# A change to a kernel

A Trainium2 kernel in raw Bass. Each change is traced through the code before it is run; then its result is given, and at the end why.

## The inputs

From the reference program:

~~~python
D_MODEL = 1024
BATCH = 1
SEQ = 512
DEPTH = 1
HEAD_DIM = 64
A_HEADS = 4
A_VDIM = 2 * HEAD_DIM
B_HEADS = 8
B_KV_HEADS = 2
B_GROUP = B_HEADS // B_KV_HEADS
A_OUT = A_HEADS * A_VDIM
B_OUT = B_HEADS * HEAD_DIM
D_MIX = A_OUT + B_OUT
A_QK = A_HEADS * 2 * HEAD_DIM
B_Q = B_HEADS * HEAD_DIM
B_KV = B_KV_HEADS * HEAD_DIM
SPLITS = (A_QK, A_QK, A_OUT, B_Q, B_KV, B_KV)
D_IN_PROJ = sum(SPLITS)
Q_BLOCK = 128
GRID_W = 64
ROPE_THETA = 10000.0
EPS = 1e-6
N_EXPERTS = 32
TOP_K = 4
D_EXPERT = 1024
SWIGLU_LIMIT = 7.0
SWIGLU_ALPHA = 1.702
MOE_BLOCK = 256
kernel_name = "hymba_diffattn_axialgqa_moe_encoder"
_drawn_inputs = setup_inputs
def setup_inputs(seed: int = 0) -> dict:
    key = jax.random.key(seed)
    ks = jax.random.split(key, 24)
    f = jnp.float32
    def nrm(k, shape, scale):
        return jax.random.normal(k, shape, f) * scale
    def gain(k, shape):
        return 1.0 + 0.02 * jax.random.normal(k, shape, f)
    L = DEPTH
    return {
        "x": jax.random.normal(ks[0], (BATCH, SEQ, D_MODEL), f),
        "norm1_g": gain(ks[1], (L, D_MODEL)),
        "w_in": nrm(ks[2], (L, D_MODEL, D_IN_PROJ), D_MODEL ** -0.5),
        "a_qnorm_g": gain(ks[3], (L, HEAD_DIM)),
        "a_knorm_g": gain(ks[4], (L, HEAD_DIM)),
        "a_lq1": nrm(ks[5], (L, HEAD_DIM), 0.1),
        "a_lk1": nrm(ks[6], (L, HEAD_DIM), 0.1),
        "a_lq2": nrm(ks[7], (L, HEAD_DIM), 0.1),
        "a_lk2": nrm(ks[8], (L, HEAD_DIM), 0.1),
        "a_subln_g": gain(ks[9], (L, A_VDIM)),
        "b_qnorm_g": gain(ks[10], (L, HEAD_DIM)),
        "b_knorm_g": gain(ks[11], (L, HEAD_DIM)),
        "w_out": nrm(ks[12], (L, D_MIX, D_MODEL), D_MIX ** -0.5),
        "norm2_g": gain(ks[13], (L, D_MODEL)),
        "router_w": nrm(ks[14], (L, D_MODEL, N_EXPERTS), D_MODEL ** -0.5),
        "router_b": nrm(ks[15], (L, N_EXPERTS), 0.01),
        "w_gate": nrm(ks[16], (L, N_EXPERTS, D_MODEL, D_EXPERT), D_MODEL ** -0.5),
        "b_gate": nrm(ks[17], (L, N_EXPERTS, D_EXPERT), 0.01),
        "w_up": nrm(ks[18], (L, N_EXPERTS, D_MODEL, D_EXPERT), D_MODEL ** -0.5),
        "b_up": nrm(ks[19], (L, N_EXPERTS, D_EXPERT), 0.01),
        "w_down": nrm(ks[20], (L, N_EXPERTS, D_EXPERT, D_MODEL), D_EXPERT ** -0.5),
        "b_down": nrm(ks[21], (L, N_EXPERTS, D_MODEL), 0.01),
    }
def setup_inputs(seed=0):
    import zlib
    import numpy as np
    out = dict(_drawn_inputs(seed))
    spreads = {}
    factors = {'a_lq1': 98.944,
     'b_qnorm_g': 8.0,
     'b_knorm_g': 6.511,
     'b_gate': 8.0,
     'b_up': 23.065,
     'b_down': 8.0,
     'a_knorm_g': 3.071,
     'router_b': 2.729}
    for name, (base, spread) in spreads.items():
        noise = np.random.default_rng([zlib.crc32(name.encode()), seed]).standard_normal(out[name].shape)
        drawn = base * np.exp(spread * noise) if base else spread * noise
        out[name] = __import__('jax').numpy.asarray(drawn.astype(out[name].dtype))
    for name, factor in factors.items():
        out[name] = (out[name] * factor).astype(out[name].dtype)
    return out
~~~

## The kernel

This version passes the check below. Parts that the changes do not touch are left out, as marked.

~~~python
from contextlib import ExitStack
import numpy as np
import concourse.bass as bass
from concourse import mybir
F32 = mybir.dt.float32
F32R = mybir.dt.float32r
I32 = mybir.dt.int32
U32 = mybir.dt.uint32
ALU = mybir.AluOpType
ACT = mybir.ActivationFunctionType
AX = mybir.AxisListType
P = 128
SEQ = 512
D = 1024
T = SEQ // P
C = D // P
HD = 64
NQK = 26
NCH = NQK // 2
VW = 640
WIN = 2304
PAIRS = 8
NU = T * PAIRS
EPS = 1e-6
LAM_INIT = 0.2
SCALE = HD ** -0.5
E = 32
TOPK = 4
SLOTS = 96
OVER = SEQ * TOPK // SLOTS
NB = E + OVER + 3
NX = NB - E
NTHR = (SEQ - 1) // SLOTS
FAR = 4096.0
LIMIT = 7.0
ALPHA = 1.702
HALF = D // 2
UNITS = 2 * C
RING = 4
ROWS = SEQ + SLOTS
K_ID, K_TRI, K_ONE, K_SLOT, K_BIDX, K_E32, K_THR, K_CUM, K_SPARE = (
    0, 128, 256, 384, 480, 480 + NX, 512 + NX, 520 + NX, 584 + NX)
K_HALF = K_SPARE + 1
K_W = K_HALF + 1
C_G1, C_G2, C_RW = 0, C, 2 * C
C_W = C_RW + C * E
V_GAIN, V_LAM, V_SUB = 0, 4 * HD, 8 * HD
V_W = V_SUB + 128
# ... lines 49 to 61 left out
    def freqs(dim):
        return np.float32(10000.0) ** (-(np.arange(0, dim, 2, dtype=np.float32) / np.float32(dim)))
# ... lines 64 to 78 left out
def encoder_layer(nc, x, w_in, w_out, w_gate, w_up, w_down, b_down, router_b,
                  consts, rope_c, slot_c, cols_c, bias_c, vecs_c, out, h2_rows):
    with ExitStack() as ctx:
        def sb(name, shape, dt=F32):
            return ctx.enter_context(nc.sbuf_tensor(name, shape, dt))
        def sem(name):
            return ctx.enter_context(nc.semaphore(name))
        bank = [ctx.enter_context(nc.psum_tensor(f"bank{i}", [P, 512], F32)) for i in range(8)]
        W = sb("weights", [P, 3 * C * D])
# ... lines 88 to 102 left out
        GT = sb("GT", [E, P])
# ... lines 104 to 111 left out
        CS = C * SLOTS
# ... lines 113 to 115 left out
        def late(n, parts=P):
            taken[0] += n
            assert taken[0] <= NCH * SEQ
            return region4[0:parts, taken[0] - n:taken[0]]
# ... lines 120 to 133 left out
        V = sb("V", [P, T, VW])
# ... lines 135 to 141 left out
        K = sb("K", [P, K_W])
# ... lines 143 to 165 left out
        M = sb("M", [P, T, E])
        R = sb("R", [P, T, E, 3])
# ... lines 168 to 173 left out
        gnow = sb("gnow", [SLOTS, 1])
        ident = K[:, K_ID:K_ID + P]
        gain = vecs[:, V_GAIN:V_GAIN + 4 * HD].rearrange("p (n d) -> p n d", n=4)
        lamv = vecs[:, V_LAM:V_LAM + 4 * HD].rearrange("p (n d) -> p n d", n=4)
# ... lines 178 to 201 left out
        lg_done, lg_read, nv_ready, e4_ready, route_ready = (
            sem("lg_done"), sem("lg_read"), sem("nv_ready"), sem("e4_ready"), sem("route_ready"))
        rank_done, pos_ready, GT_tr, GT_ready, bd_done, acc_ready, acc_stored = (
            sem("rank_done"), sem("pos_ready"), sem("GT_tr"), sem("GT_ready"), sem("bd_done"), sem("acc_ready"),
            sem("acc_stored"))
        cnt_done, nbc_ready, cum_done, table_ready = (
# ... lines 208 to 220 left out
        NCONST = 4
        ORDER = [(t, g) for t in range(T) for g in ((0, 1, 3, 4, 2) if t < T - 2 else (0, 1, 3, 4))] + [(T - 2, 2), (T - 1, 2)]
        def before(t, g):
            return max(i + 1 for i, (_, h) in enumerate(ORDER[:ORDER.index((t, g))]) if h == g)
        EARLY = {1: 0, 5: 5, 7: 7}
        LATE = {1: 1, 2: 2, 3: 3, 4: 4, 5: 6, 7: 8}
        NEXT = {0: 9, 1: 10}
        STEPS = 11
        TAIL = [(T - 2, 9), (T - 2, 10), (T - 1, 1), (T - 1, 3), (T - 1, 4), (T - 1, 5), (T - 1, 6)]
        def steps_beside(n, late):
            t, p = divmod(n, PAIRS)
            if n == NU - 2:
                return [(T - 1, 2 if late else 0)]
            if late:
                return [(t - 1, LATE[p])] if t >= 1 and p in LATE else []
            last = [(t - 2, NEXT[p])] if t >= 2 and p in NEXT else []
            return last + ([(t - 1, EARLY[p])] if t >= 1 and p in EARLY else [])
        def h2_bank(t, k):
            return bank[7] if t < T - 1 or k == 4 else bank[3]
        def bd_bank(t, k):
            return bank[7] if t < T - 1 else bank[2 + k - 9]
        h2_dram = h2_rows
        block = ctx.enter_context(nc.Block())
        def psum_pair(b, n):
            return [bank[b + i][:, 0:4 * n].rearrange("p (c s) -> p c s", c=4) for i in range(2)]
# ... lines 246 to 263 left out
            def load(dst, src, e, j, arrived):
                s = src[e, 2 * j * P:(2 * j + 2) * P, :] if isinstance(e, int) else \
                    src[bass.ds(e, 1), 2 * j * P:(2 * j + 2) * P, :].rearrange("a r n -> (a r) n")
                sp.dma_start(dst[:, 2 * j:2 * j + 2, :], s.rearrange("(c p) n -> p c n", p=P)).then_inc(arrived[j], 16)
# ... lines 268 to 288 left out
            def gate_in(b, e):
                for j in range(C // 2):
                    sp.wait_ge(gate_used, (b - 1) * C + 2 * j + 2)
                    load(wg, w_gate, e, j, wg_in)
            def up_in(b, e):
                for j in range(C // 2):
                    sp.wait_ge(up_used, (b - 1) * C + 2 * j + 2)
                    load(wu, w_up, e, j, wu_in)
            def down_in(b, e):
                for j in range(C // 2):
                    sp.wait_ge(lo_ready, (b - 1) * UNITS + RING * j + RING)
                    load(wd, w_down, e, j, wd_in)
# ... lines 301 to 313 left out
        def _(pe):
            mm, tr = nc.tensor.matmul, nc.tensor.transpose
            pe.wait_ge(K_in, 16)
            for u in range(2 * T):
# ... lines 318 to 321 left out
                for j in range(4):
                    last = tr(bank[5 + u % 3][:, j * P:(j + 1) * P], xres[:, t, (4 * h + j) * P:(4 * h + j + 1) * P], ident)
                last.then_inc(xT_tr, 1)
            def proj(t, g, c):
                n0, n1 = 512 * g, min(512 * g + 512, WIN)
                last = mm(bank[g][:, 0:n1 - n0], xT[:, c, t * P:(t + 1) * P], w_in_sb[:, c, n0:n1],
                          start=(c == 0), stop=(c == C - 1))
                if c == C - 1:
                    last.then_inc(proj_done, 1)
            def qk_transposes(t):
                pe.wait_ge(qk_rope, t + 1)
                for k in range(4):
                    w = 4 * t + k
                    pe.wait_ge(xT_ready, 2 * T)
                    if w >= 3:
                        pe.wait_ge(qkT_ready, w - 2)
                    for j in range(4 * k, min(4 * k + 4, NCH)):
                        last = tr(bank[5 + w % 3][:, (j % 4) * P:(j % 4 + 1) * P],
                                  qk[t % 2][:, 2 * j:2 * j + 2, :].rearrange("p a d -> p (a d)"), ident)
                    last.then_inc(qkT_tr, 1)
            for c in range(C):
# ... lines 343 to 354 left out
            def scores(n):
                qt, p = divmod(n, PAIRS)
                if n >= 2:
                    pe.wait_ge(exp_done, 2 * n - 2)
                kc = 4 + p if p < 4 else 12
                qc = p if p < 4 else 8 + p - 4
                for m in range(2):
                    r = slice(HD * m, HD * m + HD)
                    last = mm(bank[2 * (n % 2) + m][:, :], qkT[r, qc, qt * P:(qt + 1) * P], qkT[r, kc, :],
                              start=True, stop=True)
                last.then_inc(sc_done, 1)
            def p_transposes(n):
                qt, p = divmod(n, PAIRS)
                if n >= 1:
                    pe.wait_ge(pT_act, n)
                if p < 4:
                    if qt >= 1:
                        pe.wait_ge(pT_dve, 4 * qt)
                    pe.wait_ge(comb_done, 4 * qt + p + 1)
                else:
                    pe.wait_ge(exp_done, 2 * n + 2)
                    if n % PAIRS >= 5 or qt >= 1:
                        pe.wait_ge(pT_dve, 4 * qt + p - 4)
                for m in range(1 if p < 4 else 2):
                    for j in range(4):
                        last = tr(bank[4 + m][:, j * P:(j + 1) * P], prob[:, n % 3, m, j * P:(j + 1) * P], ident)
                last.then_inc(pT_tr, 1)
            def pv(n):
                qt, p = divmod(n, PAIRS)
                pe.wait_ge(pT_act, n + 1)
                o = bank[6][:, (n % 4) * P:(n % 4 + 1) * P]
                if p < 4:
                    if p >= 1:
                        pe.wait_ge(oA_out, 4 * qt + p)
                    elif qt >= 1:
                        pe.wait_ge(oB_out, 4 * qt)
                    for j in range(4):
                        last = mm(o, probT[:, n % 2, 0, j, :], V[:, j, p * P:(p + 1) * P], start=(j == 0), stop=(j == 3))
                else:
                    pe.wait_ge(pT_dve, 4 * qt + p - 3)
                    if p == 4:
                        pe.wait_ge(oA_out, 4 * qt + 4)
                    else:
                        pe.wait_ge(oB_out, 4 * qt + p - 4)
                    for m in range(2):
                        for j in range(4):
                            last = mm(o[:, m * HD:(m + 1) * HD], probT[:, n % 2, m, j, :],
                                      V[:, j, 512 + m * HD:512 + (m + 1) * HD], start=(j == 0), stop=(j == 3))
                last.then_inc(pv_done, 1)
            def after(t, k):
                b7 = bank[7]
                if k == 0:
                    pe.wait_ge(o_ready, 2 * t + 1)
                    if t == 0:
                        pe.wait_ge(qkT_ready, 4 * T)
                    elif t < T - 1:
                        pe.wait_ge(acc_ready, 2 * t)
                    else:
                        pe.wait_ge(nv_ready, t)
                elif k == 1:
                    pe.wait_ge(o_ready, 2 * t + 2)
                    if t == T - 1:
                        pe.wait_ge(acc_ready, 2 * t)
                    pe.wait_ge(oT_ready, 2 * t + 1)
                if k < 2:
                    for j in range(4):
                        last = tr(b7[:, j * P:(j + 1) * P], o_nat[:, t, (4 * k + j) * P:(4 * k + j + 1) * P], ident)
                    last.then_inc(oT_tr, 1)
                elif k < 4 and t == T - 1:
                    pe.wait_ge(oT_ready, 2 * t + k - 1)
                    for h in range(2):
                        for c in range(4 * (k - 2), 4 * (k - 2) + 4):
                            last = mm(bank[h][:, :], oT[:, t % 2, c, :], w_out_sb[:, c, h * 512:(h + 1) * 512],
                                      start=(c == 0), stop=(c == C - 1))
                        if k == 3:
                            last.then_inc(op_done, 1)
                elif k < 4:
                    pe.wait_ge(oT_ready, 2 * t + 2)
                    pe.wait_ge(wout_in, 16)
                    if k == 3:
                        pe.wait_ge(res_ready, 2 * t + 1)
                    for c in range(C):
                        last = mm(b7[:, :], oT[:, t % 2, c, :], w_out_sb[:, c, (k - 2) * 512:(k - 1) * 512],
                                  start=(c == 0), stop=(c == C - 1))
                    last.then_inc(op_done, 1)
                elif k < 6:
                    pe.wait_ge(h2_ready, t + 1)
                    if k == 4:
                        pe.wait_ge(res_ready, 2 * t + 2)
                    elif t < T - 1:
                        pe.wait_ge(h2T_ready, 2 * t + 1)
                    for j in range(4):
                        last = tr(h2_bank(t, k)[:, j * P:(j + 1) * P], o_nat[:, t, (4 * (k - 4) + j) * P:(4 * (k - 4) + j + 1) * P], ident)
                    last.then_inc(h2T_tr, 1)
                elif k == 6:
                    pe.wait_ge(h2T_ready, 2 * t + 2)
                    for c in range(C):
                        mm(b7[:, 0:E], h2T[:, c, :], rw[:, c, :], start=(c == 0), stop=False)
                    pe.wait_ge(const_in, 16 * NCONST)
                    mm(b7[:, 0:E], K[0:1, K_ONE:K_ONE + P], rb[:, :], start=False, stop=True).then_inc(lg_done, 1)
                elif k == 7:
                    pe.wait_ge(nv_ready, t + 1)
                    for s in range(t):
                        mm(b7[:, 0:E], K[:, K_ONE:K_ONE + P], M[:, s, :], start=(s == 0), stop=False)
                    pe.wait_ge(route_ready, t + 1)
                    mm(b7[:, 0:E], K[:, K_TRI:K_TRI + P], M[:, t, :], start=(t == 0), stop=True).then_inc(rank_done, 1)
                elif k == 8:
                    pe.wait_ge(pos_ready, t + 1)
                    tr(b7[0:E, P:2 * P], R[:, t, :, 1], ident).then_inc(GT_tr, 1)
                else:
                    pe.wait_ge(GT_ready, t + 1)
                    pe.wait_ge(bd_in, 16)
                    if k == 10 and t < T - 1:
                        pe.wait_ge(acc_ready, 2 * t + 1)
                    mm(bd_bank(t, k)[:, :], GT[:, :], bd[:, (k - 9) * 512:(k - 8) * 512], start=True, stop=True).then_inc(bd_done, 1)
            pe.wait_ge(qkT_ready, 4 * T)
            pe.wait_ge(proj_out, 5 * T)
            scores(0)
            scores(1)
            for n in range(NU):
                if n + 2 < NU:
                    scores(n + 2)
                for t, k in steps_beside(n, False):
                    after(t, k)
                p_transposes(n)
                if n >= 1:
                    pv(n - 1)
                for t, k in steps_beside(n, True):
                    after(t, k)
            pv(NU - 1)
            for t, k in TAIL:
                after(t, k)
            after(T - 1, 7)
            for t in range(T):
                last = mm(bank[4][0:E, 0:1], M[:, t, :], K[:, K_ONE:K_ONE + 1], start=(t == 0), stop=(t == T - 1))
            last.then_inc(cnt_done, 1)
            def slot_sums(b):
                pe.wait_ge(hot_ready, b + 1)
                if not isinstance(b, int) or b > 0:
                    pe.wait_ge(gidx_ready, b)
                for t in range(T):
                    last = mm(slot_ps, onehot[:, t, :], Rcur[:, t, :], start=(t == 0), stop=(t == T - 1))
                last.then_inc(slot_done, 1)
            def row_transposes(b):
                pe.wait_ge(gathered, 16 * (b + 1))
                if not isinstance(b, int) or b > 0:
                    pe.wait_ge(xg_ready, b)
                for c in range(C):
                    last = tr(xt_ps[c // 4][:, c % 4, :], xrow[0:SLOTS, c * P:(c + 1) * P], ident[0:SLOTS, 0:SLOTS])
                last.then_inc(xr_tr, 1)
            def product(w, arrived, xt, ps, used, b):
                for c in range(C):
                    if c % 2 == 0:
                        pe.wait_ge(arrived[c // 2], 16 * (b + 1))
                    for f in range(C):
                        last = mm(ps[f // 4][:, f % 4, :], w[:, c, f * P:(f + 1) * P], xt[:, c, :],
                                  start=(c == 0 and f % 4 == 0), stop=(c == C - 1), skip_group_check=True)
                    last.then_inc(used, 1)
            def gate(b):
                pe.wait_ge(xg_ready, b + 1)
                if not isinstance(b, int) or b > 0:
                    pe.wait_ge(g_read, b)
                product(wg, wg_in, xg, gate_ps, gate_used, b)
            def up(b):
                pe.wait_ge(xu_ready, b + 1)
                if isinstance(b, int) and b == 0:
                    pe.wait_ge(acc_ready, 2 * T)
                else:
                    pe.wait_ge(u_read, b)
                product(wu, wu_in, xu, up_ps, up_used, b)
            def down(b):
                pe.wait_ge(mid_lo_ready, b + 1)
                if not isinstance(b, int) or b > 0:
                    pe.wait_ge(y_ready, b)
                for u in range(UNITS):
                    c, h = divmod(u, 2)
                    y = y_ps[h][0:SLOTS, :]
                    pe.wait_ge(lo_ready, UNITS * b + u + 1)
                    mm(y, mid_hi[:, c, :], w_hi[:, u % RING, :], start=(c == 0), stop=False)
                    mm(y, mid_hi[:, c, :], w_lo[:, u % RING, :], start=False, stop=False)
                    mm(y, mid_lo[:, c, :], w_hi[:, u % RING, :], start=False, stop=(c == C - 1)).then_inc(down_used, 1)
            slot_sums(0)
            pe.wait_ge(nbc_ready, 1)
            mm(bank[4][:, 0:2 * E], nbc[:, :], K[0:E, K_CUM:K_CUM + 2 * E], start=True, stop=True).then_inc(cum_done, 1)
            for k in range(8, STEPS):
                after(T - 1, k)
            row_transposes(0)
            slot_sums(1)
            gate(0)
            row_transposes(1)
            slot_sums(2)
            up(0)
            pe.wait_ge(table_ready, 1)
            n_blocks = pe.value_load(further[0:1, 0:1], min_val=0, max_val=OVER) + E
            with pe.Fori(0, n_blocks - 1) as i:
                gate(i + 1)
                row_transposes(i + 2)
                slot_sums(i + 3)
                down(i)
                up(i + 1)
            down(n_blocks - 1)
        @block.scalar
        def _(act):
            A = nc.scalar.activation
            steps = [0]
            def link(ins):
                steps[0] += 1
                ins.then_inc(act_step, 1)
                act.wait_ge(act_step, steps[0])
            for t in range(T):
                act.wait_ge(x_in[t], 16)
                if t:
                    act.wait_ge(xss, t)
                A(xsq, xres[:, t, :], ACT.Square, accum_out=st[:, t:t + 1]).then_inc(xss, 1)
            act.wait_ge(lam_dot, 1)
            A(st[:, 10:12], st[:, 8:10], ACT.Exp).then_inc(lam_exp, 1)
            def proj_evacuate(t, g):
                b, r1 = t % 2, st[:, 4 + t:5 + t]
                if g == 0 and t >= 2:
                    act.wait_ge(qkT_tr, 4 * (t - 1))
                act.wait_ge(proj_done, ORDER.index((t, g)) + 1)
                if g < 2:
                    A(qk[b][:, 8 * g:8 * g + 8, :].rearrange("p n d -> p (n d)"), bank[g][:, :], ACT.Copy,
                      scale=r1).then_inc(proj_out, 1)
                elif g == 2:
                    A(V[:, t, 0:512], bank[g][:, :], ACT.Copy, scale=r1).then_inc(proj_out, 1)
                elif g == 3:
                    A(qk[b][:, 16:24, :].rearrange("p (j g) d -> p g j d", g=2),
                      bank[g][:, :].rearrange("p (g j d) -> p g j d", g=2, j=4), ACT.Copy,
                      scale=r1).then_inc(proj_out, 1)
                else:
                    link(A(qk[b][:, 24:26, :].rearrange("p n d -> p (n d)"), bank[g][:, 0:128], ACT.Copy, scale=r1))
                    A(V[:, t, 512:640], bank[g][:, 128:256], ACT.Copy, scale=r1).then_inc(proj_out, 1)
                    if t:
                        act.wait_ge(qk_rope, t)
                    act.wait_ge(proj_out, ORDER.index((t, g)) + 1)
                    A(t1, qk[b], ACT.Square).then_inc(qk_sq, 1)
            def qkT_evacuate(t):
                for k in range(4):
                    act.wait_ge(qkT_tr, 4 * t + k + 1)
                    n = min(4, NCH - 4 * k)
                    A(qkT[:, 4 * k:4 * k + n, t * P:(t + 1) * P],
                      bank[5 + (4 * t + k) % 3][:, 0:n * P].rearrange("p (j s) -> p j s", j=n), ACT.Copy).then_inc(qkT_ready, 1)
            act.wait_ge(root_ready, 1)
            for t, g in ORDER:
                proj_evacuate(t, g)
                if (t, g) in ((1, 2), (T - 2, 4), (T - 1, 4)):
                    qkT_evacuate(t - 1)
            qkT_evacuate(T - 1)
            def exps(n):
                act.wait_ge(max_ready, n + 1)
                if n >= 3:
                    act.wait_ge(pT_tr, n - 2)
                if n >= 4:
                    act.wait_ge(rcp_done, n - 3)
                for m in range(2):
                    A(prob[:, n % 3, m, :], bank[2 * (n % 2) + m][:, :], ACT.Exp, bias=nmx[:, n % 4, m:m + 1],
                      scale=SCALE, accum_out=rs[:, n % 4, m:m + 1]).then_inc(exp_done, 1)
            def pT_evacuate(n):
                act.wait_ge(pT_tr, n + 1)
                if n >= 2:
                    act.wait_ge(pv_done, n - 1)
                A(probT[:, n % 2, 0, :, :].rearrange("p j q -> p (j q)"), bank[4][:, :], ACT.Copy).then_inc(pT_act, 1)
            def oA_evacuate(n):
                qt, p = divmod(n, PAIRS)
                if p < 4:
                    act.wait_ge(pv_done, n + 1)
                    A(o_nat[:, qt, p * P:(p + 1) * P], bank[6][:, (n % 4) * P:(n % 4 + 1) * P], ACT.Copy).then_inc(oA_out, 1)
            def after(t, k):
                if k < 2:
                    act.wait_ge(oT_tr, 2 * t + k + 1)
                    if t >= 2 and k == 0:
                        act.wait_ge(op_done, 2 * (t - 1))
                    A(oT[:, t % 2, 4 * k:4 * k + 4, :].rearrange("p c s -> p (c s)"), bank[7][:, :], ACT.Copy).then_inc(oT_ready, 1)
                elif k == 3:
                    act.wait_ge(res_ready, 2 * t + 2)
                    if t:
                        act.wait_ge(lg_done, t)
                    A(h2T.rearrange("p c s -> p (c s)"), xres[:, t, :], ACT.Square, accum_out=st[:, 16 + t:17 + t]).then_inc(x1_ss, 1)
                elif k == 6:
                    act.wait_ge(nv_ready, t + 1)
                    A(e4[:, 0:4], v8[:, 0:4], ACT.Exp, bias=e4[:, 4:5], accum_out=e4[:, 5:6]).then_inc(e4_ready, 1)
                elif k == 8:
                    act.wait_ge(GT_tr, t + 1)
                    if t:
                        act.wait_ge(bd_done, 2 * t)
                    A(GT[:, :], bank[7][0:E, P:2 * P], ACT.Copy).then_inc(GT_ready, 1)
            exps(0)
            exps(1)
            for n in range(NU):
                if n + 2 < NU:
                    exps(n + 2)
                for t, k in steps_beside(n, False):
                    after(t, k)
                pT_evacuate(n)
                if n >= 1:
                    oA_evacuate(n - 1)
                for t, k in steps_beside(n, True):
                    after(t, k)
            for t, k in TAIL:
                after(t, k)
            for k in range(7, STEPS):
                after(T - 1, k)
            def copy_xT(b):
                act.wait_ge(xg_ready, b + 1)
                if not isinstance(b, int) or b > 0:
                    act.wait_ge(up_used, C * b)
                A(xu, xg, ACT.Copy).then_inc(xu_ready, 1)
            def sigmoid(b):
                act.wait_ge(g_ready, b + 1)
                A(sig, gact, ACT.Sigmoid, scale=ALPHA).then_inc(sig_ready, 1)
            def high_parts(b, u0, u1):
                for u in range(u0, u1):
                    c, h = divmod(u, 2)
                    if u % RING == 0:
                        act.wait_ge(wd_in[u // RING], 16 * (b + 1))
                    if not isinstance(b, int) or b > 0 or u >= RING:
                        act.wait_ge(down_used, UNITS * b + u + 1 - RING)
                    A(w_hi[:, u % RING, :], wd[:, c, h * HALF:(h + 1) * HALF], ACT.Copy).then_inc(hi_ready, 1)
            def mid_high(b):
                act.wait_ge(mid_ready, b + 1)
                if not isinstance(b, int) or b > 0:
                    act.wait_ge(down_used, UNITS * b)
                A(mid_hi[:, :, :], mid, ACT.Copy).then_inc(mid_hi_ready, 1)
            def rows_out(b):
                act.wait_ge(down_used, UNITS * (b + 1))
                act.wait_ge(now_ready, b + 1)
                if isinstance(b, int) and b == 0:
                    act.wait_ge(acc_stored, 16 * (T + 1))
                else:
                    act.wait_ge(scattered, 16 * b)
                A(y_sb[0:SLOTS, 0:512], y_ps[0][0:SLOTS, :], ACT.Copy, scale=gnow[:, 0:1])
                A(y_sb[0:SLOTS, 512:D], y_ps[1][0:SLOTS, :], ACT.Copy, scale=gnow[:, 0:1]).then_inc(y_ready, 1)
# ... lines 688 to 704 left out
        def _(dve):
            v = nc.vector
            steps = [0]
            def link(ins):
                steps[0] += 1
                ins.then_inc(dve_step, 1)
                dve.wait_ge(dve_step, steps[0])
            asked = [0]
            def rms(out, ss, width):
                asked[0] += 1
                v.tensor_scalar(out, ss, 1.0 / width, EPS, ALU.mult, ALU.add).then_inc(mean_ready, 1)
                dve.wait_ge(root_ready, asked[0])
# ... lines 717 to 759 left out
            def row_max(n):
                dve.wait_ge(sc_done, n + 1)
                for m in range(2):
                    lastk = v.tensor_reduce(mx[:, n % 4, m:m + 1], bank[2 * (n % 2) + m][:, :], AX.X, ALU.max)
                link(lastk)
                v.tensor_scalar(nmx[:, n % 4, :], mx[:, n % 4, :], -SCALE, None, ALU.mult).then_inc(max_ready, 1)
# ... lines 766 to 778 left out
            def pT_evacuate(n):
                if n % PAIRS >= 4:
                    dve.wait_ge(pT_tr, n + 1)
                    if n >= 2:
                        dve.wait_ge(pv_done, n - 1)
                    v.tensor_copy(probT[:, n % 2, 1, :, :].rearrange("p j q -> p (j q)"), bank[5][:, :]).then_inc(pT_dve, 1)
            def oB_evacuate(n):
                qt, p = divmod(n, PAIRS)
                if p >= 4:
                    dve.wait_ge(pv_done, n + 1)
                    dve.wait_ge(rcp_done, n + 1)
                    v.tensor_tensor(o_nat[:, qt, 512:1024].rearrange("p (g j d) -> p g j d", g=2, j=4)[:, :, p - 4, :],
                                    bank[6][:, (n % 4) * P:(n % 4 + 1) * P].rearrange("p (m d) -> p m d", m=2),
                                    rr[:, n % 4, :].unsqueeze(2).to_broadcast((P, 2, HD)), ALU.mult).then_inc(oB_out, 1)
            def sub_norm(qt):
                dve.wait_ge(oA_out, 4 * qt + 4)
                o = o_nat[:, qt, 0:512].rearrange("p (h d) -> p h d", h=4)
                s3 = sq.rearrange("p (h d) -> p h d", h=4)
                link(v.tensor_tensor(s3, o, o, ALU.mult))
                link(v.tensor_reduce(sub[:, 0:4], s3, AX.X, ALU.add))
                rms(sub[:, 4:8], sub[:, 0:4], 128)
                link(v.tensor_tensor(o, o, sub[:, 4:8].unsqueeze(2).to_broadcast((P, 4, P)), ALU.mult))
                v.tensor_tensor(o, o, subg[:, :].unsqueeze(1).to_broadcast((P, 4, P)), ALU.mult).then_inc(o_ready, 1)
            def after(t, k):
                b7 = bank[7]
                if k in (2, 3):
                    if t == T - 1 and k == 2:
                        return
                    for h in (0, 1) if t == T - 1 else (k - 2,):
                        dve.wait_ge(op_done, 2 * t + h + 1)
                        xx = xres[:, t, h * 512:(h + 1) * 512]
                        v.tensor_tensor(xx, (bank[h] if t == T - 1 else b7)[:, :], xx, ALU.add).then_inc(res_ready, 1)
                    if k == 3:
                        dve.wait_ge(x1_ss, t + 1)
                        rms(st[:, 20 + t:21 + t], st[:, 16 + t:17 + t], D)
                        dve.wait_ge(oT_tr, 2 * t + 2)
                        v.tensor_scalar(o_nat[:, t, :], xres[:, t, :], st[:, 20 + t:21 + t], None, ALU.mult).then_inc(h2_ready, 1)
                elif k in (4, 5):
                    h = k - 4
                    dve.wait_ge(h2T_tr, 2 * t + h + 1)
                    if t:
                        dve.wait_ge(lg_done, t)
                    v.tensor_tensor(h2T[:, 4 * h:4 * h + 4, :], h2_bank(t, k)[:, :].rearrange("p (c s) -> p c s", c=4),
                                    g2[:, 4 * h:4 * h + 4].unsqueeze(2).to_broadcast((P, 4, P)), ALU.mult).then_inc(h2T_ready, 1)
                elif k == 6:
                    dve.wait_ge(lg_done, t + 1)
                    link(v.tensor_copy(lg[:, :], b7[:, 0:E]))
                    link(v.max(v8[:, :], lg[:, :]))
                    v.tensor_scalar(e4[:, 4:5], v8[:, 0:1], -1.0, None, ALU.mult).then_inc(nv_ready, 1)
                    link(v.max_index(i8[:, :], v8[:, :], lg[:, :]))
                    link(v.tensor_copy(i8f[:, :], i8[:, :]))
                    link(v.tensor_tensor(oh4[:, :, :], K[:, K_E32:K_E32 + E].unsqueeze(1).to_broadcast((P, 4, E)),
                                         i8f[:, 0:4].unsqueeze(2).to_broadcast((P, 4, E)), ALU.is_equal))
                    v.tensor_reduce(M[:, t, :], oh4[:, :, :].rearrange("p j e -> p e j"), AX.X, ALU.add)
                    dve.wait_ge(e4_ready, t + 1)
                    link(v.reciprocal(e4[:, 6:7], e4[:, 5:6]))
                    link(v.tensor_scalar(g4[:, :], e4[:, 0:4], e4[:, 6:7], None, ALU.mult))
                    link(v.tensor_tensor(ohg[:, :, :], oh4[:, :, :], g4[:, :].unsqueeze(2).to_broadcast((P, 4, E)), ALU.mult))
                    v.tensor_reduce(R[:, t, :, 1], ohg[:, :, :].rearrange("p j e -> p e j"), AX.X, ALU.add).then_inc(route_ready, 1)
                elif k == 7:
                    dve.wait_ge(rank_done, t + 1)
                    v.scalar_tensor_tensor(out=pos[:, t, :], in0=M[:, t, :], scalar=-FAR, in1=b7[:, 0:E], op0=ALU.mult,
                                           op1=ALU.add).then_inc(pos_ready, 1)
                elif k in (9, 10):
                    h = k - 9
                    dve.wait_ge(bd_done, 2 * t + h + 1)
                    if h == 0:
                        dve.wait_ge(h2_ready, t + 1)
                    xx = xres[:, t, h * 512:(h + 1) * 512]
                    v.tensor_tensor(xx, bd_bank(t, k)[:, :], xx, ALU.add).then_inc(acc_ready, 1)
            row_max(0)
            row_max(1)
            combine(0)
            for n in range(NU):
                qt, p = divmod(n, PAIRS)
                if n + 2 < NU:
                    row_max(n + 2)
                if n + 1 < NU:
                    combine(n + 1)
                for t, k in steps_beside(n, False):
                    after(t, k)
                pT_evacuate(n)
                if n >= 1:
                    oB_evacuate(n - 1)
                    if (n - 1) % PAIRS == 4:
                        sub_norm(qt)
                    if (n - 1) % PAIRS == PAIRS - 1:
                        dve.wait_ge(oB_out, 4 * qt)
                        v.tensor_copy(sub[:, 0:1], sub[:, 4:5]).then_inc(o_ready, 1)
                for t, k in steps_beside(n, True):
                    after(t, k)
            oB_evacuate(NU - 1)
            dve.wait_ge(oB_out, 4 * T)
            v.tensor_copy(sub[:, 0:1], sub[:, 4:5]).then_inc(o_ready, 1)
            for t, k in TAIL[:-1]:
                after(t, k)
            link(v.memset(tab_base[:, 0:E], 0.0))
            link(v.tensor_copy(tab_e[:, 0:E], K[:, K_E32:K_E32 + E]))
            v.memset(y_sb[0:SLOTS, :], 0.0).then_inc(zero_ready, 1)
            after(T - 1, 6)
            after(T - 1, 7)
            def mark_slots(b, e):
                if not isinstance(b, int) or b > 0:
                    dve.wait_ge(slot_done, b)
                bc = slice(b, b + 1) if isinstance(b, int) else bass.ds(b, 1)
                ec = slice(e, e + 1) if isinstance(e, int) else bass.ds(e, 1)
                v.tensor_scalar(slot_b[:, :], K[:, K_SLOT:K_SLOT + SLOTS], tab_base[:, bc], None, ALU.add).then_inc(idx_step, 1)
                v.tensor_copy(Rcur[:, :, :], R[:, :, ec, :].rearrange("p t a k -> p t (a k)"))
                dve.wait_ge(idx_step, 3 * b + 1)
                v.tensor_tensor(onehot[:, :, :], slot_b[:, :].unsqueeze(1).to_broadcast((P, T, SLOTS)),
                                pos[:, :, ec].to_broadcast((P, T, SLOTS)), ALU.is_equal).then_inc(hot_ready, 1)
            def slot_info(b):
                bc = slice(b, b + 1) if isinstance(b, int) else bass.ds(b, 1)
                dve.wait_ge(slot_done, b + 1)
                if not isinstance(b, int) or b > 0:
                    dve.wait_ge(gathered, 16 * b)
                v.tensor_copy(si[:, 0:3], slot_ps).then_inc(idx_step, 1)
                dve.wait_ge(idx_step, 3 * b + 2)
                v.tensor_copy(gtab[:, bc], si[:, 1:2])
                v.scalar_tensor_tensor(out=si[:, 3:4], in0=si[:, 2:3], scalar=K[0:SLOTS, K_SPARE:K_SPARE + 1], in1=si[:, 0:1],
                                       op0=ALU.mult, op1=ALU.subtract).then_inc(idx_step, 1)
                dve.wait_ge(idx_step, 3 * b + 3)
                v.scalar_tensor_tensor(out=stab[:, bc], in0=si[:, 3:4], scalar=-1.0, in1=K[0:SLOTS, K_SPARE:K_SPARE + 1],
                                       op0=ALU.mult, op1=ALU.add)
                v.tensor_copy(gidx[:, :], si[:, 0:1]).then_inc(gidx_ready, 1)
            def gained(b):
                dve.wait_ge(xr_tr, b + 1)
                dve.wait_ge(slot_done, b + 2)
                if not isinstance(b, int) or b > 0:
                    dve.wait_ge(gate_used, C * b)
                    dve.wait_ge(xu_ready, b)
                v.tensor_tensor(xg[:, 0:4, :], xt_ps[0], g2[:, 0:4].unsqueeze(2).to_broadcast((P, 4, SLOTS)), ALU.mult)
                v.tensor_tensor(xg[:, 4:8, :], xt_ps[1], g2[:, 4:8].unsqueeze(2).to_broadcast((P, 4, SLOTS)),
                                ALU.mult).then_inc(xg_ready, 1)
            def gates(b, e):
                ec = slice(e, e + 1) if isinstance(e, int) else bass.ds(e, 1)
                if isinstance(b, int) and b == 0:
                    dve.wait_ge(bias_in, 16)
                    dve.wait_ge(h2_stored, 16 * T)
                v.tensor_copy(bgc[:, :].unsqueeze(2), bgate[:, :, ec]).then_inc(g_step, 1)
                v.tensor_copy(buc[:, :].unsqueeze(2), bup[:, :, ec]).then_inc(g_step, 1)
                dve.wait_ge(g_step, 2 * b + 2)
                dve.wait_ge(gate_used, C * (b + 1))
                if not isinstance(b, int) or b > 0:
                    dve.wait_ge(mid_ready, b)
                for i in range(2):
                    last = v.tensor_tensor(gact[:, 4 * i:4 * i + 4, :], gate_ps[i],
                                           bgc[:, 4 * i:4 * i + 4].unsqueeze(2).to_broadcast((P, 4, SLOTS)), ALU.add)
                last.then_inc(g_read, 1)
                dve.wait_ge(g_read, b + 1)
                v.tensor_scalar(gact, gact, LIMIT, None, ALU.min).then_inc(g_ready, 1)
            def middle(b):
                dve.wait_ge(up_used, C * (b + 1))
                for i in range(2):
                    last = v.tensor_tensor(uact[:, 4 * i:4 * i + 4, :], up_ps[i],
                                           buc[:, 4 * i:4 * i + 4].unsqueeze(2).to_broadcast((P, 4, SLOTS)), ALU.add)
                last.then_inc(u_read, 1)
                dve.wait_ge(u_read, b + 1)
                v.tensor_scalar(uact, uact, LIMIT, -LIMIT, ALU.min, ALU.max).then_inc(u_step, 1)
                dve.wait_ge(u_step, 2 * b + 1)
                dve.wait_ge(g_ready, b + 1)
                v.scalar_tensor_tensor(out=uact, in0=uact, scalar=1.0, in1=gact, op0=ALU.add, op1=ALU.mult).then_inc(u_step, 1)
                dve.wait_ge(u_step, 2 * b + 2)
                dve.wait_ge(sig_ready, b + 1)
                if not isinstance(b, int) or b > 0:
                    dve.wait_ge(mid_hi_ready, b)
                v.tensor_tensor(mid, uact, sig, ALU.mult).then_inc(mid_ready, 1)
            def mid_low(b):
                dve.wait_ge(mid_hi_ready, b + 1)
                v.tensor_tensor(mid_lo[:, :, :], mid, mid_hi[:, :, :].bitcast(F32), ALU.subtract).then_inc(mid_lo_ready, 1)
            def low_parts(b, u0, u1):
                for u in range(u0, u1):
                    c, h = divmod(u, 2)
                    dve.wait_ge(hi_ready, UNITS * b + u + 1)
                    v.tensor_tensor(w_lo[:, u % RING, :], wd[:, c, h * HALF:(h + 1) * HALF],
                                    w_hi[:, u % RING, :].bitcast(F32), ALU.subtract).then_inc(lo_ready, 1)
            def now(b):
                bc = slice(b, b + 1) if isinstance(b, int) else bass.ds(b, 1)
                if not isinstance(b, int) or b > 0:
                    dve.wait_ge(scattered, 16 * b)
                v.tensor_copy(gnow[:, :], gtab[:, bc])
                v.tensor_copy(sidx[:, :], stab[:, bc]).then_inc(now_ready, 1)
            dve.wait_ge(pos_ready, T)
            mark_slots(0, 0)
            slot_info(0)
            mark_slots(1, 1)
            dve.wait_ge(cnt_done, 1)
            link(v.tensor_copy(cnt[:, 0:1], bank[4][0:E, 0:1]))
            link(v.tensor_tensor(cnt[:, 1:1 + NTHR], K[0:E, K_THR:K_THR + NTHR], cnt[:, 0:1].to_broadcast((E, NTHR)), ALU.is_lt))
            link(v.tensor_reduce(cnt[:, 8:9], cnt[:, 1:1 + NTHR], AX.X, ALU.add))
            v.tensor_scalar(nbc[:, :], K[0:E, K_ONE:K_ONE + P], cnt[:, 8:9], None, ALU.mult).then_inc(nbc_ready, 1)
            for k in (9, 10):
                after(T - 1, k)
            gained(0)
            slot_info(1)
            mark_slots(2, 2)
            dve.wait_ge(cum_done, 1)
            link(v.tensor_copy(cum[:, :], bank[4][:, 0:2 * E]))
            link(v.tensor_tensor(le[:, :, :], cum[:, 0:E].unsqueeze(1).to_broadcast((P, NX, E)),
                                 K[:, K_BIDX:K_BIDX + NX].unsqueeze(2).to_broadcast((P, NX, E)), ALU.is_le))
            v.tensor_copy(btab[:, 3, :], le[:, :, E - 1])
            link(v.tensor_reduce(btab[:, 0, :], le[:, :, :], AX.X, ALU.add))
            link(v.tensor_scalar(tab_e[:, E:NB], btab[:, 0, :], float(E - 1), None, ALU.min))
            link(v.tensor_copy(tab_ei[:, :], tab_e[:, :]))
            link(v.tensor_tensor(le[:, :, :], le[:, :, :], cum[:, E:2 * E].unsqueeze(1).to_broadcast((P, NX, E)), ALU.mult))
            link(v.tensor_reduce(btab[:, 1, :], le[:, :, :], AX.X, ALU.add))
            link(v.tensor_tensor(btab[:, 2, :], K[:, K_BIDX:K_BIDX + NX], btab[:, 1, :], ALU.subtract))
            link(v.tensor_scalar(btab[:, 2, :], btab[:, 2, :], 1.0, float(SLOTS), ALU.add, ALU.mult))
            link(v.scalar_tensor_tensor(out=tab_base[:, E:NB], in0=btab[:, 3, :], scalar=2 * FAR, in1=btab[:, 2, :],
                                        op0=ALU.mult, op1=ALU.add))
            v.tensor_copy(further[:, :], cum[:, E - 1:E]).then_inc(table_ready, 1)
            dve.wait_ge(table_ready, 1)
            gates(0, 0)
            gained(1)
            slot_info(2)
            middle(0)
            now(0)
            mid_low(0)
            low_parts(0, 0, RING)
            n_blocks = dve.value_load(further[0:1, 0:1], min_val=0, max_val=OVER) + E
            with dve.Fori(0, n_blocks - 1) as i:
                e_next = dve.value_load(tab_ei[0:1, bass.ds(i + 1, 1)], min_val=0, max_val=E - 1)
                e_look = dve.value_load(tab_ei[0:1, bass.ds(i + 3, 1)], min_val=0, max_val=E - 1)
                mark_slots(i + 3, e_look)
                low_parts(i, RING, UNITS)
                gates(i + 1, e_next)
                gained(i + 2)
                slot_info(i + 3)
                middle(i + 1)
                now(i + 1)
                mid_low(i + 1)
                low_parts(i + 1, 0, RING)
            low_parts(n_blocks - 1, RING, UNITS)
        @block.gpsimd
        def _(pool):
            asked = [0]
            def root(a, n):
                asked[0] += 1
                pool.wait_ge(mean_ready, asked[0])
                half = K[:, K_HALF:K_HALF + 1]
                nc.gpsimd.tensor_tensor(a, a, half if n == 1 else half.to_broadcast((P, n)), ALU.pow).then_inc(root_ready, 1)
            pool.wait_ge(K_in, 16)
            root(st[:, 4:8], T)
            for t in range(T):
                root(rsq[:, :], NQK)
            root(sub[:, 4:8], 4)
            for t in range(T):
                root(st[:, 20 + t:21 + t], 1)
                pool.wait_ge(h2_ready, t + 1)
                pool.dma_start(h2_dram[t * P:(t + 1) * P, :], o_nat[:, t, :]).then_inc(h2_stored, 16)
                if t + 1 < T:
                    root(sub[:, 4:8], 4)
                if t:
                    pool.wait_ge(acc_ready, 2 * t)
                    pool.dma_start(out[(t - 1) * P:t * P, :], xres[:, t - 1, :]).then_inc(acc_stored, 16)
            pool.wait_ge(zero_ready, 1)
            pool.dma_start(out[SEQ:ROWS, :], y_sb[0:SLOTS, :]).then_inc(acc_stored, 16)
            def gather(b):
                pool.wait_ge(gidx_ready, b + 1)
                if not isinstance(b, int) or b > 0:
                    pool.wait_ge(xr_tr, b)
                pool.sem_inc(pool_turn, 1)
                pool.wait_ge(h2_stored, 16 * T)
                nc.gpsimd.indirect_dma_start(
                    out=xrow[0:SLOTS, :], out_offset=None, in_=h2_dram,
                    in_offset=bass.IndirectOffsetOnAxis(ap=gidx[:, 0:1], axis=0)).then_inc(gathered, 16)
            def scatter(b):
                pool.wait_ge(y_ready, b + 1)
                if not isinstance(b, int) or b > 0:
                    pool.wait_ge(scattered, 16 * b)
                pool.sem_inc(pool_turn, 1)
                pool.wait_ge(acc_stored, 16 * (T + 1))
                nc.gpsimd.indirect_dma_start(
                    out=out, out_offset=bass.IndirectOffsetOnAxis(ap=sidx[:, 0:1], axis=0), in_=y_sb[0:SLOTS, :],
                    in_offset=None, compute_op=ALU.add).then_inc(scattered, 16)
            gather(0)
            pool.wait_ge(acc_ready, 2 * T)
            pool.dma_start(out[(T - 1) * P:T * P, :], xres[:, T - 1, :]).then_inc(acc_stored, 16)
            gather(1)
            gather(2)
            pool.wait_ge(table_ready, 1)
            n_blocks = pool.value_load(further[0:1, 0:1], min_val=0, max_val=OVER) + E
            with pool.Fori(0, n_blocks - 1) as i:
                gather(i + 3)
                scatter(i)
            scatter(n_blocks - 1)
            pool.wait_ge(scattered, 16 * n_blocks)
            pool.wait_ge(gathered, 16 * (n_blocks + 2))
def kernel(x, norm1_g, w_in, a_qnorm_g, a_knorm_g, a_lq1, a_lk1, a_lq2, a_lk2, a_subln_g, b_qnorm_g, b_knorm_g,
           w_out, norm2_g, router_w, router_b, w_gate, b_gate, w_up, b_up, w_down, b_down):
    import concourse.bacc as _bacc
    from concourse.bass_utils import run_bass_kernel_spmd as _run
    nc = _bacc.Bacc("TRN2", target_bir_lowering=False, num_devices=1)
    def per_partition(a):
        a = np.asarray(a)[0]
        return np.moveaxis(a.reshape(-1, C, P), 2, 0).transpose(0, 2, 1).reshape(P, -1)
    k, rope, slot = shape_constants()
    arrays = {
        "x": np.asarray(x)[0], "w_in": np.asarray(w_in)[0], "w_out": np.asarray(w_out)[0],
        "w_gate": np.asarray(w_gate)[0], "w_up": np.asarray(w_up)[0], "w_down": np.asarray(w_down)[0],
        "b_down": np.asarray(b_down)[0], "router_b": np.asarray(router_b),
        "consts": k, "rope": rope, "slots": slot,
        "cols": np.concatenate([per_partition(norm1_g), per_partition(norm2_g),
                                np.asarray(router_w)[0].reshape(C, P, E).transpose(1, 0, 2).reshape(P, C * E)], axis=1),
        "bias": np.concatenate([per_partition(b_gate), per_partition(b_up)], axis=1),
        "vecs": np.concatenate([np.asarray(a) for a in (a_qnorm_g, a_knorm_g, b_qnorm_g, b_knorm_g, a_lq1, a_lk1,
                                                        a_lq2, a_lk2, a_subln_g)], axis=1),
    }
    arrays = {f"in_{n}": np.ascontiguousarray(a) for n, a in arrays.items()}
    aps = [nc.dram_tensor(n, a.shape, mybir.dt.from_np(a.dtype), kind="ExternalInput").ap() for n, a in arrays.items()]
    out = nc.dram_tensor("out_rows", (ROWS, D), F32, kind="ExternalOutput").ap()
    h2_rows = nc.dram_tensor("h2_rows", (SEQ, D), F32, kind="Internal").ap()
    (x_, w_in_, w_out_, wg_, wu_, wd_, bd_, rb_, k_, rope_, slot_, cols_, bias_, vecs_) = aps
    encoder_layer(nc, x_, w_in_, w_out_, wg_, wu_, wd_, bd_, rb_, k_, rope_, slot_, cols_, bias_, vecs_, out, h2_rows)
    got = _run(nc, [arrays], core_ids=[0]).results[0]["out_rows"]
    return got[:SEQ].reshape(1, SEQ, D)
~~~

## The check

Each version is built for the chip and then run in the instruction-level simulator with its race detector on. The run must end, and the outputs must be finite and agree with the reference within bounds. A version can fail by a data race, a semaphore race, a deadlock, NaN or inf, wrong values, a read of memory that it has not written, or a refusal by the build. The simulator fills memory that was never written with NaN and refuses most reads of bytes that still belong to an earlier tile. The race detector takes semaphore waits and drains, with what follows from them, as order. Queue order serves between TensorE's matmuls and transposes, except in the row-tile case below; on another engine it does not order a compute instruction's write after an earlier compute instruction's read, whatever the distance. It also counts as data races, when nothing orders them, two engines on one PSUM bank and 32-partition quadrant, reads included; two matmuls from different row tiles of one tiling mode into one bank and quadrant; and two Pool instructions in which different Q7 cores both read or both write the same 16 partitions, the cores being counted from each operand's start partition. A wait on an engine's compute instruction covers its earlier compute instructions. Most reads of SBUF or PSUM bytes last written under another tensor's name are refused, padding included.

## Change 1, to the kernel above

~~~diff
--- before.py
+++ after.py
@@ -482,9 +482,14 @@
                 for t, k in steps_beside(n, True):
                     after(t, k)
             pv(NU - 1)
+            def keep_warm(n):
+                for _ in range(n):
+                    mm(bank[5][:, :], ident, K[:, 0:512], start=True, stop=True)
             for t, k in TAIL:
                 after(t, k)
+                keep_warm({1: 1, 3: 3, 6: 1}.get(k, 0))
             after(T - 1, 7)
+            keep_warm(1)
             for t in range(T):
                 last = mm(bank[4][0:E, 0:1], M[:, t, :], K[:, K_ONE:K_ONE + 1], start=(t == 0), stop=(t == T - 1))
             last.then_inc(cnt_done, 1)
@@ -534,12 +539,15 @@
                     mm(y, mid_hi[:, c, :], w_lo[:, u % RING, :], start=False, stop=False)
                     mm(y, mid_lo[:, c, :], w_hi[:, u % RING, :], start=False, stop=(c == C - 1)).then_inc(down_used, 1)
             slot_sums(0)
+            keep_warm(2)
             pe.wait_ge(nbc_ready, 1)
             mm(bank[4][:, 0:2 * E], nbc[:, :], K[0:E, K_CUM:K_CUM + 2 * E], start=True, stop=True).then_inc(cum_done, 1)
-            for k in range(8, STEPS):
-                after(T - 1, k)
+            after(T - 1, 8)
+            pe.wait_ge(GT_ready, T)
             row_transposes(0)
             slot_sums(1)
+            for k in (9, 10):
+                after(T - 1, k)
             gate(0)
             row_transposes(1)
             slot_sums(2)
@@ -967,10 +975,10 @@
             link(v.tensor_tensor(cnt[:, 1:1 + NTHR], K[0:E, K_THR:K_THR + NTHR], cnt[:, 0:1].to_broadcast((E, NTHR)), ALU.is_lt))
             link(v.tensor_reduce(cnt[:, 8:9], cnt[:, 1:1 + NTHR], AX.X, ALU.add))
             v.tensor_scalar(nbc[:, :], K[0:E, K_ONE:K_ONE + P], cnt[:, 8:9], None, ALU.mult).then_inc(nbc_ready, 1)
+            gained(0)
+            slot_info(1)
             for k in (9, 10):
                 after(T - 1, k)
-            gained(0)
-            slot_info(1)
             mark_slots(2, 2)
             dve.wait_ge(cum_done, 1)
             link(v.tensor_copy(cum[:, :], bank[4][:, 0:2 * E]))
@@ -1052,9 +1060,9 @@
                     out=out, out_offset=bass.IndirectOffsetOnAxis(ap=sidx[:, 0:1], axis=0), in_=y_sb[0:SLOTS, :],
                     in_offset=None, compute_op=ALU.add).then_inc(scattered, 16)
             gather(0)
+            gather(1)
             pool.wait_ge(acc_ready, 2 * T)
             pool.dma_start(out[(T - 1) * P:T * P, :], xres[:, T - 1, :]).then_inc(acc_stored, 16)
-            gather(1)
             gather(2)
             pool.wait_ge(table_ready, 1)
             n_blocks = pool.value_load(further[0:1, 0:1], min_val=0, max_val=OVER) + E
~~~

### Trace

1. Hunks in order.
 - PE tail: a new `keep_warm(n)` writes `bank[5][:, :]` from `ident` and `K[:, 0:512]`, with no increment. It is called after TAIL steps k = 1, 3, 6 and after step 7.
 - PE after `slot_sums(0)`: `keep_warm(2)`; `after(T-1, 8)` stays, then a `GT_ready` T wait, `row_transposes(0)`, `slot_sums(1)`, and only then steps 9 and 10 (banks 2, 3).
 - DVE: `gained(0)` and `slot_info(1)` move ahead of steps 9, 10.
 - Pool: `gather(1)` moves ahead of the `acc_ready` wait and the last `out` store.

2. Operands of `keep_warm`. OVER = 2048//96 = 21, NB = 56, NX = 24, K_W = 610, so 0:512 is inside K. Output is 512 fp32, one 2 KiB bank, which the Trainium skill's PSUM page gives as the limit for one matmul. Who writes K first? PE opens with `pe.wait_ge(K_in, 16)`, and Pool reads the late column K_HALF behind the same wait. The operands are legal and written.

3. Is bank 5 still being read at the first call? Its attention reader is DVE's `pT_evacuate`, for p ≥ 4. `pv(31)` waits `pT_dve, 4*3 + 7 - 3` = 16, and DVE makes 4 per query tile, 16 in all. TAIL follows `pv(NU - 1)`, so every such read has ended. The first TAIL entries have k = 9 and 10 and call nothing; (3,1) calls one, (3,3) three, (3,6) one.

4. Could `keep_warm(2)` meet DVE's `slot_info(0)` reading `slot_ps`? The assignments are in omitted lines, so only uses can place it. `gained(b)` waits `slot_done, b + 2` before reading `xt_ps`, which fits `slot_ps` sharing an xt bank. In the loop `down(i)` and `up(i+1)` may run beside `slot_info(i+3)`, so it is in neither of their banks. The xt pair cannot contain bank 4, where `cum` lies unread while `row_transposes(0)` runs. `up(0)` waits `acc_ready, 2 * T`, fitting banks 2, 3; the added `GT_ready` wait fits xt in 6, 7. That leaves 4, 5 for y. The printed uses show no reader of bank 5 there; the placement is an inference.

5. Bank 5 later: `down` would write it on the same queue, and `rows_out` waits `down_used`. The skill's tensor engine page says matmuls complete in program order, so that wait covers the warm matmuls too.

6. Bank 7 under the new PE order. ACT's step 8 reads `bank[7][0:E, P:2 * P]` and increments `GT_ready`, the fourth time for t = 3. Formerly step 9 held this wait ahead of the transposes. Now `pe.wait_ge(GT_ready, T)` stands before `row_transposes(0)`: 4 ≥ 4. Step 8's transpose itself follows the `nbc_ready` wait, and DVE raises that after `slot_info(0)`, so the earlier slot read is past. Closed.

7. DVE order against PE. `gained(0)` needs `xr_tr` 1 and `slot_done` 2; PE issues both before steps 9, 10. `slot_sums(1)` needs `hot_ready` 2 and `gidx_ready` 1, both earlier on DVE. `slot_info(1)` needs `gathered` 16, from `gather(0)`. Steps 9, 10 then need `bd_done` 7 and 8, and PE needs only `GT_ready` and `bd_in`. No cycle. `idx_step` order is unchanged: 1, 2–3, 4, 5–6, 7.

8. Banks during this stretch. DVE reads bank 2 after `bd_done` 7 while PE may write bank 3 or start `gate(0)`; `up(0)` still waits `acc_ready` 8. Could `row_transposes(1)` overwrite xt early? It waits `xg_ready` 1 and `gathered` 32, and the latter needs `gidx_ready` 2 from `slot_info(1)`. Both reads are past.

9. Pool. `gather(1)` waits `gidx_ready` 2 and `xr_tr` 1, neither of which depends on `acc_ready` 8 or the final store. `xrow` is overwritten only after the first transposes. Can its increments satisfy a wait for 16? Each such wait on PE or DVE precedes the event that lets `gather(1)` issue. `acc_stored` still totals 4 + 1 stores = 80, and the scatter waits for it.

10. `xg` may now be written before `bd` and GT are read by steps 9, 10. Their placements are in omitted lines; no printed line shows an overlap. xres is untouched by the moved calls.

11. Forecast: passes. The riskiest new access is the PE write of bank 7 by the earlier `row_transposes(0)`, closed by `pe.wait_ge(GT_ready, T)`; the residue is the unseen placement of xt, slot and xg.

Verdict before the run: it passes the check (chance of passing: 86 in 100).

### Result

The version passed the check.

## Why change 1 passed

A near version failed with a data race:

~~~text
PsumBankConflict: PSUM bank conflict (core 0): PE WRITE(bank7) and the earlier Activation READ(bank7) both use PSUM bank 7, partitions 0-31, and nothing orders them: the earlier instruction is Activation instruction #181 and engine PE is only synchronized with Activation instructions through #180.
Prior Instruction I-2561 : ACT Activation wait:S[bd_done]>=6 out=[dt.float32@GT_set:[[128, 32], [1, 128]]] in=[dt.float32@bank7_set+128:[[512, 32], [1, 128]], 0, 1, 0] func=ActivationFunctionType.Copy  update:S[GT_ready]++1
[cut]
~~~

From that version to this one:

~~~diff
--- before.py
+++ after.py
@@ -544,4 +544,5 @@
             mm(bank[4][:, 0:2 * E], nbc[:, :], K[0:E, K_CUM:K_CUM + 2 * E], start=True, stop=True).then_inc(cum_done, 1)
             after(T - 1, 8)
+            pe.wait_ge(GT_ready, T)
             row_transposes(0)
             slot_sums(1)
@@ -975,8 +976,8 @@
             link(v.tensor_reduce(cnt[:, 8:9], cnt[:, 1:1 + NTHR], AX.X, ALU.add))
             v.tensor_scalar(nbc[:, :], K[0:E, K_ONE:K_ONE + P], cnt[:, 8:9], None, ALU.mult).then_inc(nbc_ready, 1)
+            gained(0)
+            slot_info(1)
             for k in (9, 10):
                 after(T - 1, k)
-            gained(0)
-            slot_info(1)
             mark_slots(2, 2)
             dve.wait_ge(cum_done, 1)
@@ -1060,7 +1061,7 @@
                     in_offset=None, compute_op=ALU.add).then_inc(scattered, 16)
             gather(0)
+            gather(1)
             pool.wait_ge(acc_ready, 2 * T)
             pool.dma_start(out[(T - 1) * P:T * P, :], xres[:, T - 1, :]).then_inc(acc_stored, 16)
-            gather(1)
             gather(2)
             pool.wait_ge(table_ready, 1)
~~~

The place most easily broken is PSUM bank 7. In `after(T - 1, 8)` PE transposes into `b7[0:E, P:2 * P]`, and ACT copies it out with `A(GT[:, :], bank[7][0:E, P:2 * P], ACT.Copy).then_inc(GT_ready, 1)`. Before the change, step 9's `pe.wait_ge(GT_ready, t + 1)` stood ahead of `row_transposes(0)` and `slot_sums(1)`. Moving steps 9 and 10 behind them takes that wait away.

The near version's message shows the gap: a PE write of bank 7, partitions 0-31, against Activation #181, the Copy from bank 7 into GT, with PE synchronized only through #180. Its wait `bd_done` >= 6 is `2 * t` for t = 3, so it is the last tile's copy. The message's printed part does not name the PE instruction; likely it is a transpose of `row_transposes(0)`.

This version adds `pe.wait_ge(GT_ready, T)`. Each of four tiles adds one, so 4 is met only after that copy. The rule, two engines on one bank and quadrant with nothing ordering them, is in the message and in the Trainium skill's PSUM page.

Steps 9 and 10 keep their own banks 2 and 3, and DVE now runs `gained(0)` and `slot_info(1)` first, matching PE's order.

On a chip. No chip run of this version is shown, and a pass in the simulator leaves that open.

The trace in hindsight. The forecast was right. Step 6 decided it: it names the ACT read, the lost wait of step 9 and the line that replaces it, with 4 ≥ 4 correct. One detail of step 10 is false: it puts the placement of GT in the omitted lines, while `GT = sb("GT", [E, P])` is printed and makes GT a tensor of its own; only `xg` and `bd` are unseen, and the forecast does not change. Step 4's bank placement of `slot_ps`, xt and y rested on left-out lines and was marked as an inference; the near version's message makes bank 7 as an xt or slot bank likely, and the pass settles in the simulator that no reader met `keep_warm` in bank 5. Step 10's open placement of `xg` against GT and `bd` is settled likewise. Step 9's `acc_stored` sum recounts to 16 * 5 = 80.

To carry over. When a change moves PE work ahead of a step, list the waits that step carried and check whether the moved work writes a PSUM bank whose reader only that wait covered.
